# A change to a kernel

A Trainium2 kernel in Tile. Each change is traced through the code before it is run; then its result is given, and at the end why.

## The inputs

From the reference program:

~~~python
D_MODEL = 1024
BATCH = 1
SEQ = 1024
DEPTH = 2
N_MEM = 256
X_HEADS = 4
X_HEAD_DIM = 128
X_WIDTH = X_HEADS * X_HEAD_DIM
MLA_HEADS = 12
QK_NOPE = 128
QK_ROPE = 64
V_HEAD = 128
Q_LORA = 384
KV_LORA = 256
ROPE_THETA = 10000.0
MIX_WIDTH = MLA_HEADS * V_HEAD
INNER = MIX_WIDTH + X_WIDTH
RWKV_HEAD = 64
RWKV_HEADS = MIX_WIDTH // RWKV_HEAD
DECAY_LORA = 64
ICLR_LORA = 64
GN_EPS = 64e-5
NORM_EPS = 1e-6
Q_BLOCK = 128
N_MIXERS = 2
N_MLA = (DEPTH + 1) // 2
N_RWKV = DEPTH // 2
MLA_IN = Q_LORA + KV_LORA + QK_ROPE + X_WIDTH + INNER
RWKV_SHIFT = 3 * MIX_WIDTH + DECAY_LORA + ICLR_LORA
RWKV_IN = RWKV_SHIFT + X_WIDTH + INNER
kernel_name = 'hybrid_mla_rwkv7_memxattn_gated'
_first_inputs = setup_inputs
_narrow_inputs = setup_inputs
~~~

The reference program's inputs, by name, type and shape:

~~~text
x: float32 [1, 1024, 1024]
mem: float32 [1, 256, 1024]
positions: int32 [1, 1024]
norm_g: float32 [2, 1024]
mem_norm_g: float32 [2, 1024]
w_mem_kv: float32 [2, 1024, 1024]
w_in_mla: float32 [1, 1024, 3264]
mla_q_norm_g: float32 [1, 384]
mla_kv_norm_g: float32 [1, 256]
mla_w_uq: float32 [1, 384, 2304]
mla_w_ukv: float32 [1, 256, 3072]
w_in_rwkv: float32 [1, 1024, 7296]
rwkv_mu: float32 [1, 4736]
rwkv_w0: float32 [1, 1536]
rwkv_w2: float32 [1, 64, 1536]
rwkv_a0: float32 [1, 1536]
rwkv_a2: float32 [1, 64, 1536]
rwkv_k_k: float32 [1, 1536]
rwkv_k_a: float32 [1, 1536]
rwkv_r_k: float32 [1, 1536]
rwkv_gn_w: float32 [1, 1536]
rwkv_gn_b: float32 [1, 1536]
w_out: float32 [2, 2048, 1024]
final_g: float32 [1024]
~~~

## The kernel

This version passes the check below. Parts that the changes do not touch are left out, as marked.

~~~python
from contextlib import ExitStack
import numpy as np
import concourse.bass as bass
from concourse import mybir
F32 = mybir.dt.float32
F32R = mybir.dt.float32r
BF16 = mybir.dt.bfloat16
I32 = mybir.dt.int32
AF = mybir.ActivationFunctionType
ALU = mybir.AluOpType
AX = mybir.AxisListType
PSUM = bass.MemoryType.PSUM
DRAM = bass.MemoryType.DRAM
P = 128
T = 512
S = 1024
D = 1024
# ... lines 18 to 29 stand in the diff
EPS_N, EPS_G = 1e-6, 64e-5
NEWTON = 3
TWO_PI = 6.283185307179586
HALF_PI = 1.5707963267948966
RC1 = 6.28125
RC2 = float(np.float32(round((TWO_PI - RC1) * 2.0**21) / 2.0**21))
RC3 = float(np.float32(TWO_PI - RC1 - RC2))
# ... lines 37 to 41 left out
def interleave(*gens):
    live = [[0, n, g] for g, n in gens]
    while live:
        it = min(live, key=lambda x: (x[0] + 1) / x[1])
        it[0] += 1
        if next(it[2], "end") == "end":
            live.remove(it)
class Build:
    def __init__(self, tc, A, st):
        self.tc, self.nc, self.A = tc, tc.nc, A
        self.n = 0
        pool = lambda name, bufs, **kw: st.enter_context(tc.tile_pool(name=name, bufs=bufs, **kw))
# ... lines 54 to 56 left out
        self.ws = pool("ws", 4)
        self.smp = pool("sm", 4)
# ... lines 59 to 66 left out
        self.carry = [self.dram.tile([P, P], F32, tag=f"cr{p}", name=f"cr{p}") for p in range(NH)]
        self.setup()
    def name(self, s):
        self.n += 1
        return f"{s}_{self.n}"
    def g(self, shape=(P, T), dt=F32, s="g"):
        return self.heap.tile(list(shape), dt, tag="g", name=self.name(s))
# ... lines 74 to 77 left out
    def setup(self):
        nc, A = self.nc, self.A
        self.cst = self.c([P, NCST], F32, "cst")
        self.prm = self.c([P, NPRM], F32, "prm")
        nc.sync.dma_start(self.prm[:], A["prm"])
        nc.sync.dma_start(self.cst[:, :CB], A["cst"][:, :CB])
        self.ident = self.cst[:, CI : CI + P]
        self.ones = self.cst[:, CONES : CONES + 2]
        self.bones = self.cst[:, CB : CB + P]
        self.col = lambda i: self.cst[:, CCOL + i : CCOL + i + 1]
        self.omu = self.c([P, 37], F32, "omu")
        nc.vector.tensor_scalar(self.omu[:], self.prm[:, PMU : PMU + 37], -1.0, 1.0, ALU.mult, ALU.add)
        self.oka = self.c([P, 12], F32, "oka")
        nc.vector.tensor_scalar(self.oka[:], self.prm[:, PKA : PKA + 12], -1.0, 1.0, ALU.mult, ALU.add)
    def pc(self, i):
        return self.prm[:, i : i + 1]
    def split(self, hi, lo, src):
        self.nc.scalar.copy(hi, src)
        self.nc.vector.tensor_sub(lo, src, hi.bitcast(F32))
    def split_scaled(self, src, scale, s):
        hi, lo = self.g(dt=F32R, s=s + "h"), self.g(dt=F32R, s=s + "l")
        self.nc.scalar.activation(hi[:], src, AF.Copy, scale=scale)
        self.nc.vector.scalar_tensor_tensor(lo[:], src, scale, hi[:].bitcast(F32), ALU.mult, ALU.subtract)
        return hi, lo
    def split_g(self, src, s):
        hi, lo = self.g(dt=F32R, s=s + "h"), self.g(dt=F32R, s=s + "l")
        self.split(hi[:], lo[:], src)
        return hi, lo
    def weights(self, src, cols=1024):
        nc = self.nc
        res = []
        for c in range(0, cols, T):
            n = min(T, cols - c)
            raw = self.wp.tile([P, T], F32, tag="wr", name=self.name("wr"))
            hi = self.ws.tile([P, T], F32R, tag="wh", name=self.name("wh"))
            lo = self.ws.tile([P, T], F32R, tag="wl", name=self.name("wl"))
            nc.sync.dma_start(raw[:, :n], src[:, c : c + n])
            nc.scalar.copy(hi[:, :n], raw[:, :n])
            nc.gpsimd.tensor_sub(lo[:, :n], raw[:, :n], hi[:, :n].bitcast(F32))
            res.append((hi, lo))
        return res
    def mm3(self, ps, a, b, start, stop):
        mm = self.nc.tensor.matmul
        mm(ps, a[0], b[0], start=start, stop=False)
        mm(ps, a[0], b[1], start=False, stop=False)
        mm(ps, a[1], b[0], start=False, stop=stop)
    def mmt(self):
        return self.mmp.tile([P, T], F32, tag="mm", name=self.name("mm"))
    def gemm(self, ps, w, x, K, cw=128, begin=True, end=True):
        per = T // cw
        for k in range(K):
            hi, lo = w[k // per]
            o = (k % per) * cw
            self.mm3(ps, (hi[:, o : o + cw], lo[:, o : o + cw]), x[k], begin and k == 0, end and k == K - 1)
    def squares(self, acc, x, N=T):
        nc = self.nc
        if acc is None:
            acc = self.g(s="sqa")
            nc.scalar.activation(acc[:, :N], x, AF.Square)
        else:
            sq = self.g(s="sqb")
            nc.scalar.activation(sq[:, :N], x, AF.Square)
            nc.vector.tensor_add(acc[:, :N], acc[:, :N], sq[:, :N])
        return acc
    def rsqrt(self, q, n):
        V = self.nc.vector
        y, x, u = q[:, :n], q[:, 8 : 8 + n], q[:, 16 : 16 + n]
        V.tensor_scalar(y.bitcast(I32), x.bitcast(I32), 1, None, ALU.arith_shift_right)
        V.tensor_scalar(y.bitcast(I32), y.bitcast(I32), -1.0, float(0x5F3759DF), ALU.mult, ALU.add)
        for _ in range(NEWTON):
# ... lines 148 to 170 stand in the diff
        return t
    def mem_load(self, aux):
        nc, A = self.nc, self.A
        raw = []
        for i in range(4):
            t = self.g(s="memr")
            nc.sync.dma_start(t[:], A["memT"][:, i * T : (i + 1) * T])
            raw.append(t)
        half = lambda k: raw[k // 2][:, (k % 2) * 256 : (k % 2) * 256 + 256]
        acc = None
        for k in range(8):
            acc = self.squares(acc, half(k), 256)
        return half, self.rstd(acc, D, aux, 256)
    def mem_norm(self, l, half, r):
        nc, ms = self.nc, []
        for i in range(4):
            t = self.g(s="mn")
            for j in range(2):
                k = 2 * i + j
                nc.vector.scalar_tensor_tensor(
                    t[:, j * 256 : j * 256 + 256], half(k), self.pc(PMG + l * 8 + k), r[:, :256], ALU.mult, ALU.mult
                )
            hi, lo = self.split_g(t[:], "m")
            for j in range(2):
                ms.append((hi[:, j * 256 : j * 256 + 256], lo[:, j * 256 : j * 256 + 256]))
        return ms
    def mem_kv(self, l, ms):
        nc, A = self.nc, self.A
        mk, mv = [], []
        for h in range(4):
            if h % 2 == 0:
                mk.append(self.g([P, 2, 256], s="mk"))
            w = self.weights(A["wmk"][l, h])
            ps = self.mmt()
            self.gemm(ps[:, :256], w, ms, 8)
            nc.scalar.copy(mk[-1][:, h % 2, :], ps[:, :256])
        for cb in range(2):
            ws = self.weights(A["wmv"][l, cb, 0]) + self.weights(A["wmv"][l, cb, 1])
            ps = self.mmt()
            for mb in range(2):
                for k in range(8):
                    hi, lo = ws[k // 2]
                    o = (k % 2) * 256
                    m = tuple(x[:, mb * P : mb * P + P] for x in ms[k])
                    self.mm3(
                        ps[:, mb * 256 : mb * 256 + 256], m, (hi[:, o : o + 256], lo[:, o : o + 256]), k == 0, k == 7
                    )
            t = self.g(s="mv")
            nc.scalar.copy(t[:], ps[:])
            mv.append(t)
        for i, t in enumerate(mk):
            nc.sync.dma_start(self.mkd[l][i][:].rearrange("p (h m) -> p h m", h=2), t[:])
        for i, t in enumerate(mv):
            nc.sync.dma_start(self.mvd[l][i][:], t[:])
    def softmax(self, segs, out=None):
        nc = self.nc
        sm = self.smp.tile([P, 8], F32, tag="sm", name=self.name("sm"))
        n = len(segs)
        for i, (ps, own, _) in enumerate(segs):
# ... lines 230 to 232 left out
        out = out or [self.g(s="p") for _ in segs]
        for i, (p, (ps, own, full)) in enumerate(zip(out, segs)):
# ... lines 235 to 237 left out
        if n > 1:
            nc.vector.tensor_tensor(out=sm[:, 2:3], in0=sm[:, 2:3], in1=sm[:, 3:4], op=ALU.add)
        nc.vector.reciprocal(sm[:, 4:5], sm[:, 2:3])
        for p, (ps, own, _) in zip(out, segs):
            nc.vector.tensor_scalar_mul(p[:, :own], p[:, :own], sm[:, 4:5])
        return out
    def mem_attn(self, l, h, q, s_tile, pt_tile, o_tile):
        nc = self.nc
        raw = self.g(s="mkr")
        nc.sync.dma_start(raw[:, :256], self.mkd[l][h // 2][:, h % 2 * 256 : h % 2 * 256 + 256])
        src = self.mvd[l][h // 2][:].rearrange("p (b c) -> p b c", b=2)[:, :, h % 2 * P : h % 2 * P + P]
        nc.sync.dma_start(raw[:, 256:].rearrange("p (b c) -> p b c", b=2), src)
        k = self.g(dt=F32R, s="mks")
        self.split(k[:, :256], k[:, 256:], raw[:, :256])
        k = (k[:, :256], k[:, 256:])
        v = self.g([P, 2, 2, P], F32R, s="mvs")
        self.split(v[:, 0], v[:, 1], raw[:, 256:].rearrange("p (b c) -> p b c", b=2))
        pr = []
        for j in range(4):
# ... lines 257 to 260 left out
            pr.append(p[:, j % 2 * 256 : j % 2 * 256 + 256])
            self.softmax([(ps, 256, 256)], [pr[j]])
        ps_o = o_tile()
        for mb in range(2):
            pt = pt_tile()
            for j in range(4):
                nc.tensor.transpose(pt[:, j * P : j * P + P], pr[j][:, mb * P : mb * P + P], self.ident)
# ... lines 268 to 270 left out
    def out_proj(self, l, hf, xin, fin, ring, tile, groups=((12, 16), (0, 4), (4, 8), (8, 12)), direct=None, held=None, held_tiles=()):
        nc, A = self.nc, self.A
        xs, acc, ys, kept, last = [], None, {}, [], len(groups) - 1
        def load(g):
            raw = []
            for k in range(*groups[g]):
                t = direct(k) if direct else None
                if t is None:
                    t = self.g(s="yr")
                    nc.sync.dma_start(t[:], self.ysp[l][k][hf][:])
                raw.append(t)
            for k, t in zip(range(*groups[g]), raw):
                hi, lo = ring(s="yh", dt=F32R), ring(s="yl", dt=F32R)
                self.split(hi[:], lo[:], t[:])
                ys[k] = (hi[:], lo[:])
        for g, (k0, k1) in enumerate(groups):
            if k0 not in ys:
                load(g)
            hold = held is not None and g >= held
            for m in range(8):
                if g == 0:
                    xs.append(self.g(s="xr"))
                    nc.sync.dma_start(xs[m][:], xin(m, hf))
                begin, end, first = True, True, k0
                if hold:
                    begin, end = g == held or m >= len(held_tiles), g == last
                    if m >= len(held_tiles):
                        if g < last:
                            continue
                        first = groups[held][0]
                n = (k1 - first) * P
                o = m % 2 * T + first % 4 * P
                ws = self.weights(A["wo"][l, first // 4, m // 2][:, o : o + n], n)
                if not hold or m >= len(held_tiles):
                    ps = tile()
                elif begin:
                    ps = held_tiles[m]()
                    kept.append(ps)
                else:
                    ps = kept[m]
                self.gemm(ps[:], ws, [ys[k] for k in range(first, k1)], k1 - first, begin=begin, end=end)
                if end:
                    nc.vector.tensor_add(xs[m][:], ps[:], xs[m][:])
                if g == last:
                    acc = self.squares(acc, xs[m][:])
                    fin(m, xs[m], acc)
                if m == AHEAD and g < last and not (held is not None and g + 1 > held):
                    load(g + 1)
# ... lines 319 to 325 stand in the diff
            self.split(hi[:], lo[:], x[:])
            yield hi[:], lo[:]
    def layer0(self):
        nc, A, tc = self.nc, self.A, self.tc
        with ExitStack() as st:
            pool = lambda name, bufs, **kw: st.enter_context(tc.tile_pool(name=name, bufs=bufs, **kw))
            lp = pool("l0", 1)
            psb = pool("l0b", 3, space=PSUM)
            pst = pool("l0t", 2, space=PSUM)
            pso = pool("l0o", 1, space=PSUM)
            b_tile = lambda: psb.tile([P, T], F32, tag="b", name=self.name("b"))
            t_tile = lambda: pst.tile([P, T], F32, tag="pt", name=self.name("pt"))
# ... lines 338 to 340 left out
            def load_x(hf):
                raws = [self.g(s="x") for _ in range(8)]
                for k, t in enumerate(raws):
                    nc.sync.dma_start(t[:], A["xT"][k * P : k * P + P, hf * T : hf * T + T])
                yield
                acc, xs = None, []
                xn.append(xs)
                for k, t in enumerate(raws):
                    hi, lo, g = self.g(dt=F32R, s="xh"), self.g(dt=F32R, s="xl"), self.pc(PNG + k)
                    nc.scalar.activation(hi[:], t[:], AF.Copy, scale=g)
                    nc.vector.scalar_tensor_tensor(lo[:], t[:], g, hi[:].bitcast(F32), ALU.mult, ALU.subtract)
                    xs.append((hi[:], lo[:]))
                    if hf == 1:
                        acc = self.squares(acc, t[:])
                    yield
                if hf == 0:
                    for t in raws:
                        acc = self.squares(acc, t[:])
                rx.append(self.rstd(acc, D, b_tile, out=tl([P, T], F32, f"rx{hf}")))
                yield
            def proj(i, hfs=(0, 1)):
                w = self.weights(A["wu0"][i])
                res = []
                for hf in hfs:
                    ps = self.mmt()
# ... lines 366 to 368 left out
                    res.append(t)
                return res
            raw = [[None] * 6 for _ in range(2)]
            def low(hf):
                for i in range(6):
                    w = opening.pop() if opening else self.weights(A["wu0"][i])
                    ps = self.mmt()
                    self.gemm(ps[:], w, xn[hf], 8)
                    t = raw[hf][i] = self.e("c")
                    nc.scalar.copy(t[:], ps[:])
                    nc.vector.tensor_mul(t[:], t[:], rx[hf][:])
                    yield
            def lora(i0, n, gcol, hf, alloc):
                acc = None
                for t in raw[hf][i0 : i0 + n]:
                    acc = self.squares(acc, t[:])
                r = self.rstd(acc, n * P, b_tile)
                res = []
                for i, t in enumerate(raw[hf][i0 : i0 + n]):
                    nc.vector.scalar_tensor_tensor(t[:], t[:], self.pc(gcol + i), r[:], ALU.mult, ALU.mult)
                    hi, lo = (alloc(f"c{x}{i0 + i}{hf}") for x in "hl")
# ... lines 390 to 450 left out
            def gate(m):
                res = proj(10 + m)
# ... lines 453 to 492 left out
            def project(h):
# ... lines 494 to 544 left out
            def scores(h, gq):
                hd = heads[h]
                hf, nk = gq // 2, (gq + 1) * 256
                mm = nc.tensor.matmul
                res = []
                for j in range(2):
# ... lines 551 to 555 left out
                    for kh in range((nk + T - 1) // T):
# ... lines 557 to 570 left out
                        segs.append((ps, min(T, own - k0), full))
                    res.append(self.softmax(segs, [self.e("p") for _ in segs]))
                return res
            def values(h, gq, pr):
# ... lines 575 to 593 left out
                for kb2 in range(nk // 256):
                    pt = t_tile()
                    for i in range(2):
                        for j in range(2):
                            o, kb = i * 256 + j * P, kb2 * 2 + i
                            src = pr[j][kb // 4][:, kb % 4 * P : kb % 4 * P + P]
                            nc.tensor.transpose(pt[:, o : o + P], src, self.ident)
# ... lines 601 to 609 left out
            def attend():
                tasks = [(h, gq) for h in range(NH) for gq in range(4)]
                ahead = 2
                prs = [scores(*t) for t in tasks[:ahead]]
                for i, t in enumerate(tasks):
                    if i + ahead < len(tasks):
                        prs.append(scores(*tasks[i + ahead]))
                    yield
                    values(*t, prs[i])
                    yield
            for _ in project(0):
                pass
            for _ in project(1):
                pass
            att = attend()
            for h in range(NH):
                nxt = project(h + 2) if h + 2 < NH else iter(())
                for i in range(8):
                    next(att)
                    next(nxt, None)
                for _ in nxt:
                    pass
    def layer1(self, x1, first, second):
        nc, A, tc = self.nc, self.A, self.tc
        with ExitStack() as st:
            pool = lambda name, bufs, **kw: st.enter_context(tc.tile_pool(name=name, bufs=bufs, **kw))
            lp = pool("l1", 1)
# ... lines 637 to 642 left out
            a_tile = lambda: psa.tile([P, T], F32, tag="a", name=self.name("a"))
            b_tile = lambda: psb.tile([P, T], F32, tag="b", name=self.name("b"))
            c_tile = lambda: psc.tile([P, T], F32, tag="c", name=self.name("c"))
            y_tile = lambda: psy.tile([P, T], F32, tag="y", name=self.name("y"))
            x_tile = lambda: psx.tile([P, T], F32, tag="x", name=self.name("mm"))
# ... lines 648 to 653 left out
            ARs = [tl([P, 8, 256], F32, f"AR{i}") for i in range(3)]
            XTs = [tl([P, 8, 64], F32, f"XT{i}") for i in range(2)]
# ... lines 656 to 658 left out
            self.ysp[1] = [[self.dram.tile([P, T], F32, tag=f"y1_{k}_{hf}", name=f"y1_{k}_{hf}") for hf in range(2)] for k in range(16)]
            am = self.cst[:, CAM : CAM + 256]
            env = dict(rmask=rmask, am=am, ip=ip, a_tile=a_tile, b_tile=b_tile, c_tile=c_tile, y_tile=y_tile)
            xns, twa = [None, None], [tl([P, T], F32R, f"twa{i}") for i in range(2)]
            items = [dict(AR=ARs[i % 3], XT=XTs[i % 2], U2=U2, p=i % NH, hf=i // NH, twa=twa) for i in range(2 * NH)]
            def proj(i, hf, tile=self.mmt):
                w = self.weights(A["wu1"][i])
                ps = tile()
                self.gemm(ps[:], w, xns[hf], 8)
                return ps
            def shifted(i, hf):
                ps = proj(i, hf)
                t = self.g(s="u")
                nc.scalar.activation(t[:], ps[:], AF.Copy, scale=self.omu[:, i : i + 1])
                mu = self.pc(PMU + i)
                nc.vector.scalar_tensor_tensor(t[:, 1:], ps[:, : T - 1], mu, t[:, 1:], ALU.mult, ALU.add)
                pv = prev[:, i : i + 1]
                nc.vector.scalar_tensor_tensor(t[:, 0:1], pv, mu, t[:, 0:1], ALU.mult, ALU.add)
                if hf == 0:
                    nc.vector.tensor_copy(pv, ps[:, T - 1 :])
                return t
            def begin(hf):
                def load(k):
                    t = self.g(s="x1")
                    nc.sync.dma_start(t[:], x1(k, 1))
                    return t
# ... lines 685 to 691 stand in the diff
                nc.scalar.activation(wa[0:64, :], wa[0:64, :], AF.Tanh)
                nc.scalar.copy(tw[0:64, :], wa[0:64, :])
                nc.scalar.copy(ta[64:128, :], wa[64:128, :])
                nc.vector.tensor_sub(tw[64:128, :], wa[0:64, :], tw[0:64, :].bitcast(F32))
                nc.vector.tensor_sub(ta[0:64, :], wa[64:128, :], ta[64:128, :].bitcast(F32))
            def gate(m, hf, tile=self.mmt):
                ps = proj(41 + m, hf, tile)
                sg = self.g(s="sg")
                nc.scalar.activation(sg[:], ps[:], AF.Sigmoid)
                nc.vector.tensor_mul(sg[:], ps[:], sg[:])
                return sg
            def gated(m, hf, mix, sg):
                nc.vector.tensor_mul(sg[:], mix, sg[:])
                nc.sync.dma_start(self.ysp[1][m][hf][:], sg[:])
            def project(i):
                d = items[i]
                for j, n in enumerate("rkv"):
                    d[n] = shifted(12 * j + d["p"], d["hf"])
                    yield
            def early_gates(*its):
                for i in its:
                    items[i]["sg"] = gate(items[i]["p"], items[i]["hf"])
                    yield
            def scan(i):
                d = items[i]
                if "sg" not in d:
# ... lines 718 to 723 stand in the diff
                ps = proj(37 + h, hf, x_tile)
                q = self.split_scaled(ps[:], MEM_SCALE, "qm")
                yield
                sg = gate(12 + h, hf, x_tile)
                yield
                po = self.mem_attn(1, h, (q[0][:], q[1][:]), a_tile, a_tile, x_tile)
                gated(12 + h, hf, po[:], sg)
            def finish(hf):
                res = [[], None]
                def fin(m, t, acc):
                    res[0].append(t)
                    res[1] = acc
                tile = lambda: (self.mmt if now[0] >= N else x_tile)()
                if hf == 0:
                    yield from self.out_proj(1, hf, x1, fin, self.g, tile)
                else:
                    groups = ((12, 16), (0, 4), (4, 8), (8, 10), (10, 11), (11, 12))
# ... lines 741 to 749 stand in the diff
                    yield
                yield
            def part(gen, n):
                for _ in range(n):
# ... lines 754 to 760 stand in the diff
                add(step, part(second, n), n)
            halves = [finish(0), finish(1)]
            for h in range(4):
                add(8 + h, mem_head(h, 0), 3)
                add(MH[h], mem_head(h, 1), 3)
            add(NH - 1, early_gates(9, 10, 11), 3)
            if EG:
                add(N - 1, early_gates(21, 22, 23), 3)
            for step, n in F0:
# ... lines 770 to 780 stand in the diff
                        pass
                gens = []
                for i, (f, n) in reversed(list(enumerate(stages))):
                    if 0 <= step - i < N:
                        gens.append((f(step - i), n))
# ... lines 786 to 792 stand in the diff
    def prep(self, d, env):
        p, r, k, v, AR = (d[x] for x in ("p", "r", "k", "v", "AR"))
        twa = d["twa"]
        rmask, am, a_tile = (env[x] for x in ("rmask", "am", "a_tile"))
        nc = self.nc
        mm = nc.tensor.matmul
        V, G, ACT = nc.vector, nc.gpsimd, nc.scalar
        ck = lambda t: t[:].rearrange("p (c t) -> p c t", t=64)
        w2, wh, wl = (self.w2p.tile([P, 256], dt, tag=s, name=self.name(s)) for s, dt in (("w2", F32), ("w2h", F32R), ("w2l", F32R)))
        nc.sync.dma_start(w2[:], self.A["w2a2"][p])
        ACT.copy(wh[:], w2[:])
        G.tensor_sub(wl[:], w2[:], wh[:].bitcast(F32))
        sig, a = self.g(s="sig"), self.g(s="a")
        for j, (t, bias) in enumerate(((sig, PW0), (a, PA0))):
            ps = a_tile()
            mm(ps[:], wh[:, j * P : j * P + P], twa[j][:], start=True, stop=False)
            mm(ps[:], wl[:, j * P : j * P + P], twa[j][:], start=False, stop=True)
# ... lines 810 to 812 left out
        ACT.activation(sq[:], k[:], AF.Square, scale=self.pc(PKK + p))
        ps = a_tile()
        for i in range(4):
            mm(ps[:, 2 * i : 2 * i + 2], sq[:, i * P : i * P + P], self.bones[:, 32:96:32], start=True, stop=True)
        n = self.smp.tile([P, 24], F32, tag="n", bufs=2, name=self.name("n"))
        V.tensor_scalar_max(n[:, 8:16], ps[:, 0:8], 1e-24)
        self.rsqrt(n, 8)
        V.tensor_copy(sq[:].rearrange("p (i v) -> p i v", v=64), n[:, 0:8].unsqueeze(2).broadcast_to([P, 8, 64]))
        ps = a_tile()
        for i in range(4):
            nc.tensor.transpose(ps[:, i * P : i * P + P], sq[:, i * P : i * P + P], self.ident)
        yield
        kk = sq
        V.scalar_tensor_tensor(kk[:], k[:], self.pc(PKK + p), ps[:], ALU.mult, ALU.mult)
        rk = self.g(s="rk")
        V.tensor_scalar(rk[:], a[:], self.pc(PKA + p), self.oka[:, p : p + 1], ALU.mult, ALU.add)
        G.tensor_mul(k[:], rk[:], k[:])
# ... lines 830 to 840 stand in the diff
        V.tensor_tensor(out=ck(Dm), in0=ck(L), in1=mid.broadcast_to([P, 8, 64]), op=ALU.subtract)
        G.tensor_sub(Dx[:], Dm[:], sig[:])
        f = self.smp.tile([P, 16], F32, tag="f", name=self.name("f"))
        dend = ck(Dm)[:, :, 63:64].rearrange("p c o -> p (c o)")
        lmid = mid.rearrange("p c o -> p (c o)")
        V.tensor_tensor(out=f[:, 0:7], in0=dend[:, 0:7], in1=lmid[:, 1:8], op=ALU.add)
        V.tensor_copy(f[:, 7:8], dend[:, 7:8])
        V.tensor_copy(f[:, 8:9], lmid[:, 0:1])
        ACT.activation(f[:, 0:9], f[:, 0:9], AF.Exp, scale=-C0)
        ACT.activation(L[:], Dm[:], AF.Exp, scale=-C0)
        ACT.activation(Dx[:], Dx[:], AF.Exp, scale=-C0)
        ACT.activation(Dm[:], Dm[:], AF.Exp, scale=C0)
        yield
        BK = [self.g([P, 4, P], s="BK") for _ in range(2)]
        SAV, BKT, AM = [], [], []
        for hd in range(2):
            rows, c0 = slice(hd * 64, hd * 64 + 64), hd * 64
            V.scalar_tensor_tensor(AR[rows, :, c0 : c0 + 64], ck(kk)[rows], -1.0, ck(Dx)[rows], ALU.mult, ALU.mult)
            V.tensor_mul(AR[rows, :, 128 + c0 : 128 + c0 + 64], ck(r)[rows], ck(L)[rows])
        for i in range(2):
# ... lines 861 to 866 stand in the diff
            nc.tensor.transpose(ps[:, i * P : i * P + P], v[:, i * P : i * P + P], self.ident)
        pv = ps[:].rearrange("p (c f) -> p c f", f=P)
        for i in range(2):
            SAV.append(self.g([P, 4, P], s="SAV"))
            sv = SAV[i][64:128].rearrange("p (c two) f -> p c two f", two=2)
            ACT.copy(sv[:, :, 0, :], pv[0:64, 2 * i : 2 * i + 2, :])
            ACT.copy(sv[:, :, 1, :], pv[64:128, 2 * i : 2 * i + 2, :])
        for i in range(2):
            yield
            ps = a_tile()
            for j in range(4):
                nc.tensor.transpose(ps[:, j * P : j * P + P], BK[i][:, j, :], self.ident)
            BKT.append(self.g([P, 4, P], s="BKT"))
            ACT.copy(BKT[i][:].rearrange("p c f -> p (c f)"), ps[:])
        yield
        for i in range(4):
            yield
            ps = a_tile()
            for j in range(2):
                c = 2 * i + j
                mm(ps[:, j * 256 : j * 256 + 256], BK[c // 4][:, c % 4, :], AR[:, c, :], start=True, stop=True)
            AM.append(self.g([P, 2, 256], s="AM"))
            V.tensor_tensor(
                out=AM[i][:], in0=ps[:].rearrange("p (c f) -> p c f", f=256),
                in1=am.unsqueeze(1).broadcast_to([P, 2, 256]), op=ALU.mult,
# ... lines 892 to 896 left out
        for b in range(2):
            for i in range(4):
                src = AM[i][32 * b : 32 * b + 32, :, 0:128].rearrange("p c (h t) -> p c h t", h=2)
                dst = sysd[b, 4 * i : 4 * i + 4].rearrange("(c h) r t -> r c h t", h=2)
                for c in range(2):
                    nc.sync.dma_start(dst[:, c], src[:, c, :, 32 * b : 32 * b + 32])
        for i in range(4):
            src = AM[i][0:32, :, 0:128].rearrange("p c (h t) -> p c h t", h=2)
            ACT.copy(A21[:, 4 * i : 4 * i + 4, :].rearrange("p (c h) t -> p c h t", h=2), src[:, :, :, 32:64])
        d.update(f=f, SAV=SAV, BKT=BKT, AM=AM, bonus=bonus, inv=inv, sysd=sysd)
    def invert(self, d, env):
        XT, U2, inv, sysd = (d[x] for x in ("XT", "U2", "inv", "sysd"))
        A21 = inv[0:32]
        ip, b_tile = env["ip"], env["b_tile"]
        nc = self.nc
        mm = nc.tensor.matmul
        V, G, ACT = nc.vector, nc.gpsimd, nc.scalar
        As = ip.tile([P, 32, 32], F32, tag="As", name=self.name("As"))
        nc.sync.dma_start(
            As[:].rearrange("p a b -> p (a b)"),
            sysd[:].rearrange("b s r t -> (b s) (r t)").unsqueeze(1).broadcast_to([32, 4, 1024]),
# ... lines 918 to 922 left out
        for u in range(31, 0, -1):
# ... lines 924 to 927 left out
            E.tensor_tensor(
                out=tmp[:, 0:u, 0:n], in0=As[:, 0:u, u : u + 1].broadcast_to([P, u, n]),
                in1=U[:, u : u + 1, i0:8].broadcast_to([P, u, n]), op=ALU.mult,
            )
            E.tensor_tensor(out=U[:, 0:u, i0:8], in0=U[:, 0:u, i0:8], in1=tmp[:, 0:u, 0:n], op=ALU.add)
        yield
        Uc = [inv[32:64], inv[64:96]]
        for ih in range(2):
            yield
            ps = b_tile()
            for i in range(4):
                nc.tensor.transpose(ps[0:32, i * P : i * P + P], U[:, :, ih * 4 + i], self.ident)
            for b in range(2):
                src = ps[0:32, :].rearrange("p (i s c) -> p i s c", i=4, c=4)[:, :, b * 16 : b * 16 + 16, :]
                dst = Uc[b][:, :, ih * 16 : ih * 16 + 16].rearrange("p s (i c) -> p i s c", c=4)
                ACT.copy(dst, src)
        yield
        X1 = self.g([32, 16, 32], s="X1")
        V.transpose(X1[:].rearrange("p a b -> p (a b)"), Uc[0].rearrange("p a b -> p (a b)"))
        for q in range(4):
            V.tensor_copy(
# ... lines 949 to 951 left out
        for hd in range(2):
            r0 = hd * 64
            for b in range(2):
                V.tensor_copy(
                    XT[r0 + 32 * b : r0 + 32 * b + 32, :, 32 * b : 32 * b + 32],
                    Uc[b].rearrange("p (c h) t -> p c h t", h=2)[:, :, hd, :],
                )
        ps = b_tile()
        for g4 in range(4):
            mm(
# ... lines 962 to 968 left out
        for q in range(4):
            ACT.copy(
                M1[32 * q : 32 * q + 32], ps[32 * q : 32 * q + 32, :].rearrange("p (g f) -> p g f", f=P)[:, :, 32 * q : 32 * q + 32]
            )
        ps = b_tile()
        for g4 in range(4):
            mm(ps[0:32, g4 * P : g4 * P + P], M1[:, g4, :], U2[:, g4, :], start=True, stop=True)
        for hd in range(2):
# ... lines 977 to 983 stand in the diff
        V, G, ACT = nc.vector, nc.gpsimd, nc.scalar
# ... lines 985 to 993 stand in the diff
        for i in range(2):
            py = y_tile()
            for j in range(4):
# ... lines 997 to 1004 stand in the diff
                mm(pa[0:64, :P], XT[:, c, :], gm[:], start=True, stop=True)
                V.tensor_copy(SAV[i][0:64, j, :], pa[0:64, :P])
# ... lines 1007 to 1019 stand in the diff
            src = py[:].rearrange("p (a c f) -> p a c f", a=2, c=2)
            for b in range(2):
                for hd in range(2):
                    ACT.copy(
# ... lines 1024 to 1029 stand in the diff
        V.tensor_reduce(m[:, 0:8], yg, AX.X, ALU.add)
        V.scalar_tensor_tensor(yg, wide(m[:, 0:8]), -1.0 / 64, yg, ALU.mult, ALU.add)
        ys = self.g([P, 8, 64], s="ys")
        ACT.activation(ys[:], yg, AF.Square)
# ... lines 1034 to 1044 stand in the diff
    with ExitStack() as st:
        b = Build(tc, A, st)
        nc = b.nc
        b.layer0()
        x1d = [[b.dram.tile([P, T], F32, tag=f"x1_{m}_{hf}", name=f"x1_{m}_{hf}") for hf in range(2)] for m in range(8)]
        xT = lambda m, hf: A["xT"][m * P : m * P + P, hf * T : hf * T + T]
        x1 = lambda m, hf: x1d[m][hf][:]
        first = [[[], None], [[], None]]
        def keep(hf):
            def fin(m, t, acc):
                nc.sync.dma_start(x1(m, hf), t[:])
                first[hf][0].append(t)
                first[hf][1] = acc
            return fin
        halves = [b.out_proj(0, hf, xT, keep(hf), b.e, b.mmt) for hf in range(2)]
        for _ in halves[0]:
            pass
        b.layer1(x1, first, halves[1])
def host_constants():
    f = np.float32
    c = np.zeros((P, NCST), f)
    i = np.arange(P)
    c[:, CI : CI + P] = np.eye(P)
    c[:, CONES : CONES + 2] = 1.0
    blk = (i[:, None] // 64 == i[None, :] // 64).astype(f)
    c[:, CB : CB + P] = blk
    s, t = i % 64, i % 64
# ... lines 1072 to 1083 left out
def layout(inp):
    a = {k: np.asarray(v) for k, v in inp.items()}
    con = np.ascontiguousarray
    def blocks(w, cw=128):
        K, N = w.shape[0] // P, w.shape[1] // cw
        return con(w.reshape(K, P, N, cw).transpose(2, 1, 0, 3).reshape(N, P, K * cw))
    d = {}
    d["xT"] = con(a["x"][0].T)
# ... lines 1092 to 1095 left out
    cols = np.concatenate([np.arange(640), 640 + eo, 640 + eo, np.arange(704, 3264)])
    d["wu0"] = blocks(w[:, cols])
    w = a["mla_w_uq"][0].reshape(384, NH, 192)
    nope = w[:, :, :128].reshape(384, NH * P)
    rope = w[:, :, 128:][:, :, eo].reshape(384, NH * 64)
    d["wuq"] = blocks(np.concatenate([nope, rope], axis=1))
    w = a["mla_w_ukv"][0].reshape(256, NH, 256)
    d["wkn"] = blocks(w[:, :, :128].reshape(256, NH * P))
    d["wv"] = blocks(w[:, :, 128:].reshape(256, NH * P), 256)
    wm = a["w_mem_kv"]
    d["wmk"] = np.stack([blocks(wm[l][:, :512]) for l in range(2)])
    d["wmv"] = con(np.stack([blocks(wm[l][:, 512:], 256) for l in range(2)]).reshape(2, 2, P, 2, 1024).transpose(0, 1, 3, 2, 4))
# ... lines 1108 to 1110 left out
    w2, a2 = (a["rwkv_" + n][0].reshape(64, NH, P).transpose(1, 0, 2) for n in ("w2", "a2"))
# ... lines 1112 to 1133 left out
~~~

## The check

Each version is built for the chip and then run in the instruction-level simulator with its race detector on. The run must end, and the outputs must be finite and agree with the reference within bounds. A version can fail by a data race, a semaphore race, a deadlock, NaN or inf, wrong values, a read of memory that it has not written, or a refusal by the build. The simulator fills memory that was never written with NaN and refuses most reads of bytes that still belong to an earlier tile. Tile gives a tile its slot at its first write; tiles of one tag take their slots in the order in which the code first writes them, while other ready work may be reordered; a deadlock over slots is found when the kernel is built.

## Change 1, to the kernel above

~~~diff
--- before.py
+++ after.py
@@ -18,12 +18,13 @@
 NH = 12
 C0 = float(np.exp(-0.5))
 S0 = (10, 10, 0)
-B0 = 12
+B0 = 10
 MH = (13, 14, 15, 16)
 EG = 1
 AHEAD = 5
+SC, NM = 11, 11
 F0 = ((20, 4), (21, 4), (22, 4), (23, 8), (24, 13))
-F1 = ((25, 12), (26, 24))
+F1 = ((25, 12), (26, 18), (27, 6))
 ATT_SCALE = float(192.0 ** -0.5)
 MEM_SCALE = float(128.0 ** -0.5)
 NEG = -1.0e30
@@ -148,23 +149,27 @@
             V.tensor_mul(u, y, y)
             V.scalar_tensor_tensor(u, u, -0.5, x, ALU.mult, ALU.mult)
             V.scalar_tensor_tensor(y, u, 1.5, y, ALU.add, ALU.mult)
+    def rstd_rows(self, acc, width, aux, N=T):
+        nc = self.nc
+        n = 2 * N // P
+        ps = aux()
+        for i in range(0, n, 2):
+            nc.tensor.matmul(ps[:, i : i + 2], acc[:, i * 64 : i * 64 + P], self.ones, start=True, stop=True)
+        q = self.smp.tile([P, 24], F32, tag="n", bufs=2, name=self.name("n"))
+        nc.vector.tensor_scalar(q[:, 8 : 8 + n], ps[:, :n], 1.0 / width, EPS_N, ALU.mult, ALU.add)
+        self.rsqrt(q, n)
+        w = self.g(s="rw")
+        nc.vector.tensor_copy(w[:, :N].rearrange("p (i t) -> p i t", t=P), q[:, 0:n:2].unsqueeze(2).broadcast_to([P, n // 2, P]))
+        return w
+    def rstd_spread(self, w, aux, N=T, out=None):
+        ps = aux()
+        for i in range(0, N, P):
+            self.nc.tensor.transpose(ps[:, i : i + P], w[:, i : i + P], self.ident)
+        r = out or self.g(s="rstd")
+        self.nc.scalar.copy(r[:, :N], ps[:, :N])
+        return r
     def rstd(self, acc, width, aux, N=T, out=None):
-        nc = self.nc
-        n = N // P
-        ps = aux()
-        for i in range(n):
-            nc.tensor.matmul(ps[:, 2 * i : 2 * i + 2], acc[:, i * P : i * P + P], self.ones, start=True, stop=True)
-        q = self.smp.tile([P, 24], F32, tag="n", bufs=2, name=self.name("n"))
-        nc.vector.tensor_scalar(q[:, 8 : 8 + 2 * n], ps[:, : 2 * n], 1.0 / width, EPS_N, ALU.mult, ALU.add)
-        self.rsqrt(q, 2 * n)
-        w = self.g(s="rw")
-        nc.vector.tensor_copy(w[:, :N].rearrange("p (i t) -> p i t", t=P), q[:, 0 : 2 * n : 2].unsqueeze(2).broadcast_to([P, n, P]))
-        ps = aux()
-        for i in range(n):
-            nc.tensor.transpose(ps[:, i * P : i * P + P], w[:, i * P : i * P + P], self.ident)
-        r = out or self.g(s="rstd")
-        nc.scalar.copy(r[:, :N], ps[:, :N])
-        return r
+        return self.rstd_spread(self.rstd_rows(acc, width, aux, N), aux, N, out)
     def normed(self, x, gcol, r, N=T):
         t = self.g(s="nrm")
         self.nc.vector.scalar_tensor_tensor(t[:, :N], x, self.pc(gcol), r[:, :N], ALU.mult, ALU.mult)
@@ -319,7 +324,10 @@
                 yield
     def norm_split(self, xs, acc, gcol, aux, second=0):
         nc = self.nc
-        r = self.rstd(acc, D, aux)
+        w = self.rstd_rows(acc, D, aux)
+        yield None
+        yield None
+        r = self.rstd_spread(w, aux)
         for k, x in enumerate(xs):
             nc.vector.scalar_tensor_tensor(x[:], x[:], self.pc(gcol + k), r[:], ALU.mult, ALU.mult)
             hi, lo = ((self.e if k < second else self.g)(s=s, dt=F32R) for s in ("xnh", "xnl"))
@@ -685,7 +693,8 @@
                 xs = first[0][0] if hf == 0 else map(load, range(8))
                 xns[hf] = []
                 for x in self.norm_split(xs, first[hf][1], PNG + 8, a_tile, 6 * hf):
-                    xns[hf].append(x)
+                    if x:
+                        xns[hf].append(x)
                     yield
             def low_rank(hf):
                 wa, (tw, ta) = shifted(36, hf), twa
@@ -718,6 +727,10 @@
                     d["sg"] = gate(d["p"], d["hf"])
                     yield
                 yield from self.scan(d, env)
+                yield
+            def norm(i):
+                d = items[i]
+                yield from self.norm(d, env)
                 nc.sync.dma_start(self.ysp[1][d["p"]][d["hf"]][:], d["sg"][:])
                 yield
             def mem_head(h, hf):
@@ -741,9 +754,12 @@
                     direct = lambda k: items[NH + k]["sg"] if 8 <= k < 12 else None
                     tiles = (self.mmt, self.mmt, x_tile, a_tile, a_tile, b_tile)
                     rest = iter((c_tile, y_tile))
-                    turn = lambda: next(rest)() if now[0] > N + 2 else tile()
-                    yield from self.out_proj(1, hf, x1, fin, self.g, turn, groups, direct, 3, tiles)
-                r = self.rstd(res[1], D, self.mmt)
+                    turn = lambda: next(rest)() if now[0] > N + 3 else tile()
+                    yield from self.out_proj(1, hf, x1, fin, self.e, turn, groups, direct, 3, tiles)
+                w = self.rstd_rows(res[1], D, self.mmt)
+                yield
+                yield
+                r = self.rstd_spread(w, self.mmt)
                 for m, x in enumerate(res[0]):
                     nc.vector.scalar_tensor_tensor(x[:], x[:], self.pc(PFG + m), r[:], ALU.mult, ALU.mult)
                     nc.sync.dma_start(A["out"][m * P : m * P + P, hf * T : hf * T + T], x[:])
@@ -754,7 +770,7 @@
                     next(gen, None)
                     yield
             N, now = 2 * NH, [0]
-            stages = [(project, 4), (lambda i: self.prep(items[i], env), 18), (lambda i: self.invert(items[i], env), 13), (scan, 13)]
+            stages = [(project, 4), (lambda i: self.prep(items[i], env), 18), (lambda i: self.invert(items[i], env), 13), (scan, SC), (norm, NM)]
             extra = {}
             add = lambda step, gen, n: extra.setdefault(step, []).append((gen, n + 1))
             for step, n in enumerate(S0):
@@ -770,11 +786,11 @@
                 add(step, part(halves[0], n), n)
             for step, n in F1:
                 add(step, part(halves[1], n), n)
-            interleave((part(second, B0), B0), (begin(0), 8))
+            interleave((part(second, B0), B0), (begin(0), 10))
             low_rank(0)
             other = begin(1)
-            add(NH - 1, part(other, 6), 6)
-            for step in range(N + 3):
+            add(NH - 1, part(other, 8), 8)
+            for step in range(N + 4):
                 now[0] = step
                 if step == NH:
                     for _ in other:
@@ -786,7 +802,7 @@
                 interleave(*gens, *extra.get(step, []))
                 if step == NH:
                     low_rank(1)
-            now[0] = N + 3
+            now[0] = N + 4
             for g in halves:
                 for _ in g:
                     pass
@@ -830,11 +846,6 @@
         G.tensor_mul(a[:], a[:], kk[:])
         yield
         V.scalar_tensor_tensor(rk[:], r[:], self.pc(PRK + p), k[:], ALU.mult, ALU.mult)
-        ps = a_tile()
-        mm(ps[:], self.bones, rk[:], start=True, stop=True)
-        bonus = rk
-        V.tensor_mul(bonus[:], ps[:], v[:])
-        yield
         L, Dm, Dx = self.g(s="L"), self.g(s="Dm"), sig
         V.tensor_tensor_scan(L[:], rmask[:], sig[:], 0.0, ALU.mult, ALU.add)
         mid = ck(L)[:, :, 31:32]
@@ -861,6 +872,11 @@
             cs = slice(i * 4, i * 4 + 4)
             V.tensor_mul(BK[i][:, :, 0:64], ck(a)[:, cs], ck(Dm)[:, cs])
             V.tensor_mul(BK[i][:, :, 64:128], ck(k)[:, cs], ck(Dm)[:, cs])
+        yield
+        ps = a_tile()
+        mm(ps[:], self.bones, rk[:], start=True, stop=True)
+        bonus = rk
+        V.tensor_mul(bonus[:], ps[:], v[:])
         yield
         ps = a_tile()
         for i in range(4):
@@ -977,7 +993,7 @@
             src = ps[0:32, :].rearrange("p (c h t) -> p c h t", h=2, t=32)
             ACT.copy(XT[hd * 64 : hd * 64 + 32, :, 32:64], src[:, :, hd, :])
     def scan(self, d, env):
-        p, hf, AR, XT, f, SAV, BKT, AM, bonus = (d[x] for x in ("p", "hf", "AR", "XT", "f", "SAV", "BKT", "AM", "bonus"))
+        p, hf, AR, XT, f, SAV, BKT, AM = (d[x] for x in ("p", "hf", "AR", "XT", "f", "SAV", "BKT", "AM"))
         c_tile, y_tile = env["c_tile"], env["y_tile"]
         nc = self.nc
         mm = nc.tensor.matmul
@@ -985,9 +1001,7 @@
         ck = lambda t: t[:].rearrange("p (c t) -> p c t", t=64)
         S0 = self.g([P, 4, P], s="S0")
         cur = S0[:, 0, :]
-        if hf == 0:
-            G.memset(cur, 0.0)
-        else:
+        if hf == 1:
             nc.sync.dma_start(cur, self.carry[p][:])
             V.tensor_scalar_mul(cur, cur, f[:, 8:9])
         Y = self.g([P, 4, P], s="yT")
@@ -997,8 +1011,10 @@
                 c = i * 4 + j
                 AMc = AM[c // 2][:, c % 2, :]
                 pg = c_tile()
-                mm(pg[:, :P], AMc[64:128, 0:P], SAV[i][64:128, j, :], start=True, stop=False)
-                mm(pg[:, :P], AR[:, c, 0:P], cur, start=False, stop=True)
+                fresh = hf == 0 and c == 0
+                mm(pg[:, :P], AMc[64:128, 0:P], SAV[i][64:128, j, :], start=True, stop=fresh)
+                if not fresh:
+                    mm(pg[:, :P], AR[:, c, 0:P], cur, start=False, stop=True)
                 gm = self.smp.tile([P, P], F32, tag="gm", bufs=2, name=self.name("gm"))
                 V.tensor_mul(gm[:], pg[:, :P], self.bones)
                 pa = c_tile()
@@ -1007,13 +1023,18 @@
                 pn = c_tile()
                 mm(pn[:, :P], BKT[i][:, j, :], SAV[i][:, j, :], start=True, stop=True)
                 o = j * P
-                mm(py[:, o : o + P], AR[:, c, P:256], cur, start=True, stop=False)
-                mm(py[:, o : o + P], AMc[:, P:256], SAV[i][:, j, :], start=False, stop=True)
+                if not fresh:
+                    mm(py[:, o : o + P], AR[:, c, P:256], cur, start=True, stop=False)
+                mm(py[:, o : o + P], AMc[:, P:256], SAV[i][:, j, :], start=fresh, stop=True)
                 fc = f[:, c : c + 1]
-                sc = self.smp.tile([P, P], F32, tag="sc", bufs=3, name=self.name("sc"))
-                ACT.activation(sc[:], cur, AF.Copy, scale=fc)
-                cur = S0[:, (c + 1) % 4, :]
-                V.scalar_tensor_tensor(cur, pn[:, :P], fc, sc[:], ALU.mult, ALU.add)
+                new = S0[:, (c + 1) % 4, :]
+                if fresh:
+                    V.tensor_scalar_mul(new, pn[:, :P], fc)
+                else:
+                    sc = self.smp.tile([P, P], F32, tag="sc", bufs=3, name=self.name("sc"))
+                    ACT.activation(sc[:], cur, AF.Copy, scale=fc)
+                    V.scalar_tensor_tensor(new, pn[:, :P], fc, sc[:], ALU.mult, ALU.add)
+                cur = new
                 if c == 7 and hf == 0:
                     nc.sync.dma_start(self.carry[p][:], cur)
                 yield
@@ -1024,6 +1045,11 @@
                         Y[b * 64 : b * 64 + 64, 2 * i : 2 * i + 2, hd * 64 : hd * 64 + 64],
                         src[hd * 64 : hd * 64 + 64, :, b, hd * 64 : hd * 64 + 64],
                     )
+        d["Y"] = Y
+    def norm(self, d, env):
+        p, bonus, Y, sg, y_tile = d["p"], d["bonus"], d["Y"], d["sg"], env["y_tile"]
+        nc = self.nc
+        V, G, ACT = nc.vector, nc.gpsimd, nc.scalar
         yg = Y[:].rearrange("p i (h v) -> p (i h) v", h=2)
         m = self.smp.tile([P, 24], F32, tag="m", bufs=2, name=self.name("m"))
         wide = lambda x: x.unsqueeze(2).broadcast_to([P, 8, 64])
@@ -1034,11 +1060,12 @@
         V.tensor_reduce(m[:, 8:16], ys[:], AX.X, ALU.add)
         V.tensor_scalar(m[:, 8:16], m[:, 8:16], 1.0 / 64, EPS_G, ALU.mult, ALU.add)
         self.rsqrt(m, 8)
+        yield
         G.tensor_tensor(out=yg, in0=yg, in1=wide(m[:, 0:8]), op=ALU.mult)
+        yield
         ps = y_tile()
         for i in range(4):
             nc.tensor.transpose(ps[:, i * P : i * P + P], Y[:, i, :], self.ident)
-        sg = d["sg"]
         V.scalar_tensor_tensor(bonus[:], ps[:], self.pc(PGW + p), bonus[:], ALU.mult, ALU.add)
         V.scalar_tensor_tensor(sg[:], bonus[:], self.pc(PGB + p), sg[:], ALU.add, ALU.mult)
 def trunk(tc, A):
~~~

### Trace

1. Hunks in order.
 - Constants: `B0` 12 to 10, new `SC, NM = 11, 11`, `F1` becomes `(25,12),(26,18),(27,6)`. `S0 = (10, 10, 0)` is context and stays.
 - `rstd` is split into `rstd_rows` (tag "n", heap tile "rw", one aux bank) and `rstd_spread` (one aux bank).
 - `norm_split` yields None twice between the halves; `begin` filters with `if x`.
 - `scan` wrapper ends in a bare `yield`; new local `norm(i)` stores `sg` to `ysp`.
 - `finish`: `turn` threshold N+3, ring `self.e`, two yields.
 - Stage list gets a fifth stage; the loop is `range(N + 4)`; `begin(0)` weight 10; `part(other, 8)`.
 - `prep`: the bonus matmul moves after BK.
 - `scan` method: memset dropped, `fresh` path added; the tail moves to method `norm` via `d["Y"]`.

2. `rstd_rows`: old `n` was N//P, new `n = 2 * N // P`. For N=512, n=8 and i = 0,2,4,6, so columns i*64 = 0,128,256,384 and PSUM columns 0..7, as before. `q[:, 8:16]` is written, `rsqrt(q, 8)` runs, `q[:, 0:8:2]` gives 4 columns and the broadcast is [P,4,P]. For N=256, n=4: columns 0 and 128, 2 blocks. The spread loop transposes at 0,128,256,384. Same arithmetic in both cases.

3. `norm_split` now yields None, None, then eight pairs: 10 yields. Could None reach `xns`? `if x:` drops it, and a pair of APs is a non-empty tuple, hence true. `begin(0)` runs to its end inside `interleave`. `begin(1)` gets 8 nexts at step 11 (2 None, k=0..5), and `for _ in other` at step 12 takes k=6,7. Complete for `xns[1]`.

4. `scan` with hf=0, c=0: `fresh` is true. `pg` gets one matmul with start=True, stop=True; `py` gets one with start=True, stop=True. Who reads S0 slot 0 without the memset? `cur` is read only under `not fresh` and by the `sc` activation, also in the else branch. `new = S0[:, 1, :]` is written by `V.tensor_scalar_mul(new, pn, fc)`, one PSUM tensor input and an SBUF scalar. c=1 reads slot 1; c=3 writes slot 0 and c=4 reads it; c=7 writes slot 0, which goes to `carry`. For hf=1 slot 0 comes from the carry DMA. Zero state makes the dropped products zero, so values agree.

5. `prep`: `rk` is written before the scan of decays, and `mm(ps[:], self.bones, rk[:])` reads it three yields later. Is `rk` or `v` overwritten between? The printed lines between write L, Dm, Dx (=`sig`), f, BK and AR only. `v` is next read by its transpose, after the bonus product. `d.update(... bonus=bonus ...)` still finds the name.

6. `norm` stage: item i projects at step i, scans at i+3 and norms at i+4. `d["Y"]`, `d["sg"]` and `d["bonus"]` are set by step i+3. AR (i%3) and XT (i%2) are not used by `norm`. `V, G, ACT` and `m` are defined locally. Item 23 norms at step 27, the last trip of `range(28)`. G multiplies SBUF operands only, which is legal since GpSimd never sees PSUM there.

7. `finish(1)`: yields per group are 8,8,8,6,6,8 (m>=6 skips by `continue` in groups 3 and 4), 44 in all. `F1` sums 12+18+6 = 36, as the old 12+24. `load(3)` is at next 22, in step 26, and needs items 20 and 21, normed at 24 and 25. Next 31 is in step 27 and loads item 22, normed at 26. Group 5 loads item 23 after the loop, `now` = 28 > 27, and `turn` takes `rest` for m=6 and 7 only: two entries, two uses. Closed.

8. Longer lives of Y, bonus and sg on tag "g" and the move to `self.e` depend on buffer counts in the left-out pool lines. No total can be formed.

9. `B0`: who finishes `second`? It is `b.out_proj(0, 1, ...)` with the default four groups and `held` None. The `yield` at the foot of the m loop gives 4*8 = 32 yields, and each next executes one m before yielding. Drivers before: `part(second, 12)`, then `S0` 10+10+0, total 32, exactly all. Now: 10+10+10... to be counted exactly: `B0` 10, step 0 10, step 1 10, step 2 0, total 30.

10. Could the two missing trips be run elsewhere? `part` does `for _ in range(n): next(gen, None)`, so no draining. In layer1 the final `for g in halves` is over `halves = [finish(0), finish(1)]`, which does not hold `second`. `for _ in other` drains `begin(1)`. `trunk` drains only `halves[0]` and passes `halves[1]` as `second`; nothing follows `b.layer1`. The left-out layer1 lines lie before the stages, and the old sum of exactly 32 leaves nothing for them to do.

11. What do nexts 31 and 32 do? Next 24 ends g=2; next 30 is g=3, m=5. Nexts 31 and 32 are g=3, m=6 and m=7, with g == last, so they alone call `fin(6, ...)` and `fin(7, ...)`. `fin` does `nc.sync.dma_start(x1(m, hf), t[:])`. Thus `x1d[6][1]` and `x1d[7][1]` are never written, and `first[1][1]` lacks two squares.

12. Who reads them? `begin(1)` uses `map(load, range(8))`, lazily: `load(6)` and `load(7)` run at step 12 with `nc.sync.dma_start(t[:], x1(k, 1))`. `finish(1)` reads `xin(6, 1)` and `xin(7, 1)` again at step 25. Both are reads of DRAM tiles with no writer anywhere.

13. Weighing: the scan, norm, rstd and F1 rewrites close by lines quoted above. The `B0` cut is certain on every schedule: 30 of 32 trips of the second half's projection. The first consequence is the load of `x1d[6][1]`, a DRAM tile never written and so without a slot. NaN downstream, or a refusal at build for the same cause, are the neighbouring forms; the forecast is a read of unwritten memory.

Verdict before the run: it reads memory that it has not written, or goes out of bounds (chance of passing: 4 in 100).

### Result

The version produced NaN or inf.

~~~text
NonfiniteError: x1_6_1_9288 has 65536 nan elements, 100%
~~~

## Trying a fix

Steps 9 to 12 found it. The message's x1_6_1 is x1d[6][1], and 65536 is its 128 x 512 elements. The repair must supply two more trips of second; S0[0] takes them, so the shortened B0 can stay.

~~~diff
--- before.py
+++ after.py
@@ -18,5 +18,5 @@
 NH = 12
 C0 = float(np.exp(-0.5))
-S0 = (10, 10, 0)
+S0 = (12, 10, 0)
 B0 = 10
 MH = (13, 14, 15, 16)
~~~

The drivers of second now total 10 + 12 + 10 = 32, so fin stores all eight blocks before step 11 loads them. Trip 22, with load(3), again ends step 0 as in the passing kernel. The moved trips 11 and 12 allocate no heap tile. What remains is a fault hidden so far: a longer life of Y or sg, or the self.e ring in finish(1), though the build already accepted those. Chance of passing: 88 in 100.

The patched version passed the check.

The passing run bears out that two trips of `second` were missing. The patch cures the fault and adds no order beyond those trips; the shorter opening stays, while step 0 takes 12 trips instead of 10. `B0 = 12` was another place to mend. The forecast's "before step 11 loads them" is false for two blocks: k=6 and 7 are loaded at step 12. The patched version was not run on a chip.

## Why change 1 failed

The deciding rule comes from the code: every trip of a hand-driven generator that holds needed work has to be driven. Before the change, 12+10+10 calls met it exactly, with no drain behind them. The NaN fill is the checker's rule.

A chip would be harmed too: with the stores missing from the program, layer 1 would read whatever HBM holds there, and two squares are missing from `first[1][1]` (not run).

The trace in hindsight. The cause was reached; the form differs. Steps 9 to 11 decided it; recounted, they hold.

Step 5 is false at "three yields later": the printed code has two, one after the `Dm` exponential and one after BK.

Step 13 is right that the tile is never written, but false in "and so without a slot" and in "the forecast is a read of unwritten memory" as the form of the report. The kernel built, and the run reported NaN in a named tile.

Step 7's counts of 44 and 36 hold, as do 10 yields in step 3 and the slots in step 4. Step 8 rested on left-out pool lines; a deadlock over slots is found when the kernel is built, and both the failing and the patched version were built and run, so none was found in them. The patched version passed, so no second fault showed in the check.

To carry over. When a change alters how many times a hand-driven generator is advanced, or how many times it yields, add up every `next` against its yields and check that something drains the rest, because its last trips may hold the only stores of a DRAM tile.
